# Modulated transformer block with two attention branches and routed expert feed-forward

A Trainium2 kernel in Tile, and a series of changes to it. Each change is traced through the code, then its result is given.

The first phase takes ten token tiles in the sequence ORDER: each is normalised, transposed on pe and multiplied by w_in as high and low float32r parts, and evac moves the PSUM results to SBUF, deferring the last tile's scaled writes as last_scaled. The PSUM pool psa serves three tags, "s", "x" and "m", with 3, 2 and 3 banks. The second phase interleaves q_up, ka_prep and the steps of prep_a, after which a Runner emits the attention units of the first branch with the preparation of later head pairs spread among them. The second attention branch, the output projection, routing and the experts follow. Tile derives every semaphore from tile accesses, and pools opened with reuse_waits="tile" hand their memory on tile by tile.

## The inputs

The reference program's inputs, by name, type and shape:

~~~text
x: float32 [1, 1024, 1024]
c: float32 [1, 1024]
ctx: float32 [1, 256, 1024]
c_ctx: float32 [1024]
w_mod: float32 [1, 1024, 6144]
b_mod: float32 [1, 6144]
norm_attn: float32 [1, 1024]
norm_ffn: float32 [1, 1024]
w_in: float32 [1, 1024, 1440]
sink: float32 [1, 8]
q_norm: float32 [1, 384]
kv_norm: float32 [1, 256]
w_q_up: float32 [1, 384, 768]
w_kv_up: float32 [1, 256, 1024]
w_out: float32 [1, 1024, 1024]
w_router: float32 [1, 1024, 16]
w_gate: float32 [1, 16, 1024, 512]
w_up: float32 [1, 16, 1024, 512]
w_down: float32 [1, 16, 512, 1024]
norm_final: float32 [1024]
~~~

## The kernel

This version passes the check below. Parts that the changes do not touch are left out, as marked.

~~~python
from contextlib import ExitStack
import numpy as np
import concourse.bass as bass
import concourse.tile as tile
from concourse import mybir
from concourse._compat import with_exitstack
from concourse.masks import make_identity
F32 = mybir.dt.float32
F32R = mybir.dt.float32r
BF = mybir.dt.bfloat16
I32 = mybir.dt.int32
AF = mybir.ActivationFunctionType
OP = mybir.AluOpType
AX = mybir.AxisListType
PSUM = bass.MemoryType.PSUM
DRAM = bass.MemoryType.DRAM
D = 1024
S = 1024
CL = 256
NT = 8
NCT = 2
NK = NT + NCT
WIN = 1440
HA = 8
HB = 8
SC_A = 0.125
SC_B = 96 ** -0.5
NE = 16
CAP = 128
DFF = 512
EPS = 1e-6
NEG = -1e30
def f32(ap):
    return ap.bitcast(F32)
def row(src, off, n, parts):
    return bass.AP(tensor=src.tensor, offset=src.offset + off, ap=[[0, parts], [1, n]])
@with_exitstack
def tile_backbone(ctx: ExitStack, tc, x, c, ctxt, c_ctx, w_mod, b_mod, norm_attn, norm_ffn, w_in,
# ... lines 39 to 47 left out
    class Pool:
        def __init__(self, name, side="left", space=None):
            kw = dict(name=name, bufs=1, side=side, reuse_waits="tile")
            if space is not None:
                kw["space"] = space
            self.g = tc.tile_pool(**kw)
            self.p = self.g.__enter__()
        def tile(self, shape, dt, name, bufs=1, tag=None):
            return self.p.tile(shape, dt, name=name, tag=tag or name, bufs=bufs)
        def close(self):
            self.g.__exit__(None, None, None)
# ... lines 59 to 61 left out
    pe = nc.tensor
    def copy(eng, o, i, scale=None):
        if eng is act:
            if scale is None:
                act.activation(o, i, AF.Copy)
            else:
                act.activation(o, i, AF.Copy, scale=scale)
        else:
            eng.tensor_copy(o, i)
    def split(hi_eng, lo_eng, hi, lo, src):
        copy(hi_eng, hi, src)
        lo_eng.tensor_sub(lo, src, f32(hi))
    dram = Pool("dram", space=DRAM)
    h2d = dram.tile([S, D + NE], F32, "h2d")
    accd = dram.tile([S, D], F32, "accd")
    mixd = [dram.tile([D, 512], F32, f"mixd{i}") for i in range(2)]
    rcd = dram.tile([HA + HB, S], F32, "rcd")
    mrd = dram.tile([1, 2 * D], F32, "mrd")
    modd = dram.tile([4, D], F32, "modd")
    con = Pool("con")
    ident = con.tile([128, 128], F32, "ident")
    make_identity(nc, ident)
    identb = con.tile([128, 128], BF, "identb")
    dve.tensor_copy(identb, ident)
    vc = con.tile([128, 21], F32, "vc")
    cs = con.tile([128, 2, 8], F32, "cs")
    vr = con.tile([21, 128], F32, "vr")
# ... lines 89 to 92 left out
    sinkb = con.tile([128, HA], F32, "sinkb")
    nc.sync.dma_start(out=sinkb, in_=row(sink, 0, HA, 128))
    sink8 = con.tile([128, HA], F32, "sink8")
    ones = con.tile([128, 128], F32, "ones")
    dve.memset(ones, 1.0)
    neghalf = con.tile([128, 1], F32, "neghalf")
    pool.memset(neghalf, -0.5)
    def rstd_of(p, ss, n):
        r = p.tile([128, 1], F32, "rstd", bufs=4)
        pool.tensor_scalar(r, ss, 1.0 / n, EPS, op0=OP.mult, op1=OP.add)
        pool.tensor_tensor(out=r, in0=r, in1=neghalf, op=OP.pow)
        return r
    p1b = Pool("p1b", side="right")
    ckv = p1b.tile([128, NK, 256], F32, "ckv")
    kr = p1b.tile([128, NK, 32], F32, "kr")
    rb = p1b.tile([128, NT, 64], F32, "rb")
    cjunk = p1b.tile([128, 256], F32, "cjunk")
    p1a = Pool("p1a", side="right")
    p1c = Pool("p1c", side="right")
    cq = p1c.tile([128, NT, 384], F32, "cq")
    ra = p1c.tile([128, NT, 128], F32, "ra")
    qa = p1a.tile([128, NT, 512], F32, "qa")
    ka = p1a.tile([128, NK, 128], F32, "ka")
    va = p1a.tile([128, NK, 128], F32, "va")
    mq = p1a.tile([128, 3, 128], F32, "mq")
    mlr = p1b.tile([128, 2, 128], BF, "mlr")
    ph1 = Pool("ph1")
    shb = ph1.tile([128, D], F32, "shb")
    scb = ph1.tile([128, D], F32, "scb")
# ... lines 122 to 124 left out
    def bank(tag, shape=(128, 512)):
        return psa.tile(list(shape), F32, tag, bufs={"s": 3, "x": 2, "m": 3}[tag])
# ... lines 127 to 137 left out
    c4 = con.tile([128, 2, 16], F32R, "c4")
# ... lines 139 to 141 left out
    bsel = con.tile([1, 4], F32, "bsel")
    dve.memset(bsel, 0.0)
    dve.memset(bsel[:, 0:2], 1.0)
    sel = con.tile([4, 2], F32, "sel")
    dve.tensor_add(sel, ident[:4, 0:2], ident[:4, 2:4])
    psm = [bank(t, (4, 512)) for t in ("s", "s", "s", "x")]
    xts = {}
    def load_x(t):
        xt = ph1.tile([128, D], F32, "xt", bufs=3)
        src = xr[t * 128:(t + 1) * 128] if t < NT else cr[(t - NT) * 128:(t - NT + 1) * 128]
        nc.sync.dma_start(out=xt, in_=src)
        xts[t] = xt
    rst = {}
    BIG = 4
    sjunk = ph1b.tile([128, D], BF, "sjunk")
    def stats(t):
        xt = xts[t]
        ss = ph1b.tile([128, 1], F32, "ss", bufs=3)
        act.activation(sjunk, xt, AF.Square, accum_out=ss)
        rst[t] = rstd_of(ph1b, ss, D)
    for n in range(4):
        pe.matmul(psm[n], bsel, brow[:, n * 512:(n + 1) * 512], start=True, stop=False)
    for k in range(8):
        wmh = wmp.tile([128, 2 * D], F32R, "wmh", bufs=2)
        wml = wmp.tile([128, 2 * D], F32R, "wml", bufs=2)
        for q in range(2):
            wm = wmp.tile([128, D], F32, "wm", bufs=6)
            nc.sync.dma_start(out=wm, in_=wmr[k * 128:(k + 1) * 128, q * D:(q + 1) * D])
            sl = slice(q * D, (q + 1) * D)
            split(act, dve, wmh[:, sl], wml[:, sl], wm)
            for w_ in (wmh, wml):
# ... lines 173 to 175 left out
    load_x(0)
    nc.sync.dma_start(out=scb, in_=row(norm_attn, 0, D, 128))
    def mod_finish():
        for n in (2, 0, 3, 1):
            copy((act, dve)[n // 2], mr[:, n * 512:(n + 1) * 512], psm[n])
        for n in range(2):
            for o in (D, 0):
                pb = bank("m")
                pe.matmul(pb, sel[:, 0:1].to_broadcast([4, 128]),
                          mr[:, o + n * 512:o + (n + 1) * 512], start=True, stop=True)
                sl = slice(n * 512, (n + 1) * 512)
                if o:
                    dve.scalar_tensor_tensor(scb[:, sl], pb, 1.0, scb[:, sl], op0=OP.add, op1=OP.mult)
                else:
                    act.activation(shb[:, sl], pb, AF.Copy)
            front(0, (n,))
    hT = {}
    def front(t, hs=None):
        if t not in rst:
            stats(t)
        xt, r = xts[t], rst[t]
        for sl in (slice(0, D),) if hs is None else [slice(512 * i, 512 * i + 512) for i in hs]:
            dve.scalar_tensor_tensor(xt[:, sl], xt[:, sl], r, scb[:, sl], op0=OP.mult, op1=OP.mult)
            (pool if hs is None else dve).tensor_add(xt[:, sl], xt[:, sl], shb[:, sl])
        hT[t] = xt
    def trans(t):
        h = hT[t]
        hb = ph1b.tile([128, 2, 8, 128], F32R, "hb", bufs=2)
        hh, hl = hb[:, 0], hb[:, 1]
        hT[t] = (h, hh, hl)
        for b in range(2):
            pt = bank("m").rearrange("p (a b) -> p a b", a=4)
            for j in range(4):
                kk = 4 * b + j
                pe.transpose(pt[:, j], h[:, kk * 128:(kk + 1) * 128], ident)
            split(act, dve, hh[:, 4 * b:4 * b + 4], hl[:, 4 * b:4 * b + 4], pt)
    def rope(dst, src, tab, w, nh, eng):
        n = w // 4
        t1 = ph1b.tile([128, 512], F32, "rt1")[:, :nh * w]
        t2 = ph1b.tile([128, 512], F32, "rt2")[:, :nh * w]
        s3 = src
        v = lambda a: a.rearrange("p (h w) -> p h w", w=w)
        dve.tensor_mul(v(t1), s3, tab[:, None, 0:w].to_broadcast([128, nh, w]))
        v5 = lambda a: a.rearrange("p h (a c n) -> p h a c n", a=2, c=2)
        s5 = v5(s3)
        t5 = v5(v(t2))
        sn = tab[:, w:2 * w].rearrange("p (a c n) -> p a c n", a=2, c=2)
        for cc in range(2):
            dve.tensor_mul(t5[:, :, :, cc], s5[:, :, :, 1 - cc],
                           sn[:, None, :, cc].to_broadcast([128, nh, 2, n]))
        eng.tensor_add(dst, v(t1), v(t2))
    ORDER = (0, 1, 2, 3, 4, 5, 6, 8, 9, 7)
    def proj(ts, hook=None, lag=0):
        pss = []
        for t in ts:
            lat = t < NT
            groups = [(0, 512), (512, 512), (1024, 416)] if lat else [(512, 256), (1152, 288)]
            pss.append((groups, [bank(g) for g in (("s", "s", "s") if ORDER.index(t) % 2 == 0 else ("x", "x", "m"))[:len(groups)]]))
        for s in range(8 + lag * (len(ts) - 1)):
            if hook is not None:
                hook(s, pss)
            for j, (t, (groups, ps)) in enumerate(zip(ts, pss)):
                k = s - j * lag
                if not 0 <= k < 8:
                    continue
                h, hh, hl = hT[t]
                for m, (st, mv) in enumerate(((hh, wih), (hh, wil), (hl, wih))):
                    for (o, n), p in zip(groups, ps):
                        pe.matmul(p[:, :n], st[:, k], mv[k][:, o:o + n], start=(k == 0 and m == 0),
                                  stop=(k == 7 and m == 2))
        return [ps for _, ps in pss]
    def evac(t, ps):
        lat = t < NT
        pl = ph1b if lat and t != ORDER[-1] else p1b
        kt = t + NCT if lat else t - NT
        pk = ps[1] if lat else ps[0]
        pz = ps[2] if lat else ps[1]
        act.activation(va[:, kt], pk[:, 128:256], AF.Copy)
        junk = ph1b.tile([128, 512], F32, "rt1") if lat else cjunk
        ss = pl.tile([128, 4], F32, "ss2", bufs=2)
        o = 128 if lat else 0
        act.activation(junk[:, 0:256], pz[:, o:o + 256], AF.Square, accum_out=ss[:, 0:1])
        rk = rstd_of(pl, ss[:, 0:1], 256)
        if lat:
            act.activation(junk[:, 0:256], pk[:, 256:512], AF.Square, accum_out=ss[:, 1:2])
            act.activation(junk[:, 256:384], pz[:, 0:128], AF.Square, accum_out=ss[:, 2:3])
            pool.tensor_add(ss[:, 3:4], ss[:, 1:2], ss[:, 2:3])
            rq = rstd_of(pl, ss[:, 3:4], 384)
        else:
            act.activation(ka[:, kt], pk[:, 0:128], AF.Copy)
            act.activation(kr[:, kt], pz[:, 256:288], AF.Copy)
        def scaled():
            if lat:
                act.activation(cq[:, t, 0:256], pk[:, 256:512], AF.Copy, scale=rq)
                act.activation(cq[:, t, 256:384], pz[:, 0:128], AF.Copy, scale=rq)
            act.activation(ckv[:, kt], pz[:, o:o + 256], AF.Copy, scale=rk)
        def ropes():
            if lat:
                rope(qa[:, t].rearrange("p (h w) -> p h w", w=64),
                     ps[0].rearrange("p (h w) -> p h w", w=64), ra[:, t], 64, 8, pool)
                rope(ka[:, kt].rearrange("p (h w) -> p h w", w=64),
                     pk[:, 0:128].rearrange("p (h w) -> p h w", w=64), ra[:, t], 64, 2, pool)
                rope(kr[:, kt].rearrange("p (h w) -> p h w", w=32),
                     pz[:, 384:416].rearrange("p (h w) -> p h w", w=32), rb[:, t], 32, 1, dve)
        if t == ORDER[-1]:
            ropes()
            return scaled
        scaled()
        ropes()
    wih, wil = [], []
    wst_ = {}
    HW = WIN // 2
    def win_load(i):
        k, q = divmod(i, 2)
        wst_[i] = ph1b.tile([128, 768], F32, "wst", bufs=BIG, tag="big")[:, :HW]
        nc.sync.dma_start(out=wst_[i], in_=winr[k * 128:(k + 1) * 128, q * HW:(q + 1) * HW])
    def win_split(k):
        h_ = phw.tile([128, WIN], F32R, f"wih{k}")
        l_ = phw.tile([128, WIN], F32R, f"wil{k}")
        for q in range(2):
            sl = slice(q * HW, (q + 1) * HW)
            split(act, pool if q or not k else dve, h_[:, sl], l_[:, sl], wst_.pop(2 * k + q))
        wih.append(h_)
        wil.append(l_)
    def late_consts():
        pool.memset(mq, 0.0)
        pool.affine_select(out=mq[:, 0], in_=mq[:, 0], pattern=[[1, 128]], compare_op=OP.is_ge, fill=NEG,
                           base=0, channel_multiplier=-1)
        pool.affine_select(out=mq[:, 2], in_=mq[:, 2], pattern=[[-1, 128]], compare_op=OP.is_ge, fill=NEG,
                           base=0, channel_multiplier=1)
        dve.tensor_copy(mlr[:, 0], mq[:, 2])
        dve.tensor_copy(mlr[:, 1], mq[:, 0])
        dve.tensor_scalar(sink8, sinkb, 1.0 / SC_A, None, op0=OP.mult)
    win_load(0)
    win_load(1)
# ... lines 311 to 325 left out
    LAG = 3
# ... lines 327 to 358 left out
    FR = {2: (4,), 3: (5,), 4: (6, 7), 5: (8,), 6: (9,)}
    def cq_pe(b, k):
        pt = bank("x" if b else "s")
        for j in range(4):
            pe.transpose(pt[:, j * 128:(j + 1) * 128], cq[:, 4 * b + j, k * 128:(k + 1) * 128], ident)
        return pt
    cq0 = []
    def step(t, k):
        i = ORDER.index(t)
        if k == 5 and i + 1 < NK:
            trans(ORDER[i + 1])
        if i + 1 == NK and k >= 5:
            cq0.append(cq_pe(0, k - 5))
    for t in ORDER[2:]:
# ... lines 373 to 382 left out
        if t == 6:
            wqf = []
            for k in range(3):
                w = ph1b.tile([128, 768], F32, "wqf", bufs=BIG, tag="big")
# ... lines 387 to 392 left out
    wqh = ph2.tile([128, 3, 768], F32R, "wqh")
    wql = ph2.tile([128, 3, 768], F32R, "wql")
    cqh = ph2.tile([128, 3, S], F32R, "cqh")
    cql = ph2.tile([128, 3, S], F32R, "cql")
    for k in range(3):
        split(act, dve, wqh[:, k], wql[:, k], wqf[k])
    def cq_split(b, k, pt):
        sl = slice(512 * b, 512 * b + 512)
        act.activation(cqh[:, k, sl], pt, AF.Copy, scale=vc[:, 16 + k:17 + k])
        dve.scalar_tensor_tensor(cql[:, k, sl], pt, vc[:, 16 + k:17 + k], f32(cqh[:, k, sl]),
                                 op0=OP.mult, op1=OP.subtract)
# ... lines 404 to 409 left out
    qb = qbp.tile([128, NT, 768], F32, "qb")
    pk = Pool("pk")
    def finish_steps(pl, h, ou, e8):
        st = {}
        hh = h if e8 is not None else HA + h
        def s0():
            l8 = pl.tile([128, 8], F32, "l8", bufs=3)
            nc.scalar.dma_start(out=l8, in_=ou[64:65, :])
            st["l"] = l8
        def s1():
# ... lines 420 to 424 left out
            r = pl.tile([64, S], F32, "rbc", bufs=1)
            nc.sync.dma_start(out=r, in_=rcd[hh:hh + 1].to_broadcast([64, S]))
            st["r"] = r
        def s2():
            for hf in range(2):
                sl = slice(512 * hf, 512 * hf + 512)
                pool.tensor_mul(ou[0:64, sl], ou[0:64, sl], st["r"][:, sl])
                nc.sync.dma_start(out=mixd[hf][hh * 64:(hh + 1) * 64, :], in_=ou[0:64, sl])
        return list(zip((1, 6, 13), (s0, s1, s2)))
    def finish_fast(pl, h, ou, hf):
# ... lines 435 to 437 left out
        def s0():
            pt = bank("m", (128, 4))
            for j in range(4):
                pe.matmul(pt[:, j:j + 1], ou[64:65, o + j * 128:o + (j + 1) * 128], ones[64:65, 0:1],
                          start=True, stop=True)
            st["l"] = pl.tile([128, 4], F32, "lf", bufs=2)
            dve.reciprocal(st["l"], pt)
        def s1():
            pt = bank("m", (64, 512))
            for j in range(4):
                pe.matmul(pt[:, j * 128:(j + 1) * 128], st["l"][:, j:j + 1].to_broadcast([128, 64]), ident,
                          start=True, stop=True)
            dve.tensor_mul(ou[0:64, o:o + 512], ou[0:64, o:o + 512], pt)
            (pool if hf else nc.sync).dma_start(out=mixd[hf][hh * 64:(hh + 1) * 64, :], in_=ou[0:64, o:o + 512])
        return list(zip((2, 3), (s0, s1)))
    class Runner:
        def __init__(self):
            self.at = {}
            self.u = 0
        def add(self, u, f):
            self.at.setdefault(u, []).append(f)
        def run(self, units, emit_s, emit_pv, la):
# ... lines 460 to 474 left out
    PB = [3, 5]
    def softmax_parts(pl, ps, n, scale):
        pf = pl.tile([128, 512], F32, "pf", bufs=PB[0])
        ph = pl.tile([128, 512], F32R, "ph", bufs=PB[1])
        lo = pl.tile([128, 512], F32R, "pl", bufs=PB[1])
        act.activation(ph[:, :n], ps[:, :n], AF.Exp, scale=scale)
        act.activation(pf[:, :n], ps[:, :n], AF.Exp, scale=scale)
        return pf, ph, lo
    kst = [pk.tile([128, NK * 128], F32R, f"ks{g}") for g in range(2)]
    k1t = [pk.tile([65, NK * 128], F32R, f"k1{g}") for g in range(2)]
    vah = pk.tile([128, NK, 2, 130], F32R, "vah")
    vas = va.rearrange("p t (g d) -> p t g d", g=2)
    def va_prep(t0, t1):
        dve.tensor_copy(vah[:, t0:t1, :, 0:64], vas[:, t0:t1])
        pool.tensor_sub(vah[:, t0:t1, :, 66:130], vas[:, t0:t1], f32(vah[:, t0:t1, :, 0:64]))
    KG = ((0, 2), (2, 6), (6, 10))
    def ka_prep(g, t0, t1):
        n = (t1 - t0) * 128
        pt = bank("m")
        for t in range(t0, t1):
            pe.transpose(pt[:, (t - t0) * 128:(t - t0 + 1) * 128], ka[:, t], ident)
        sl = slice(t0 * 128, t1 * 128)
        pg, other = slice(64 * g, 64 * g + 64), slice(64 - 64 * g, 128 - 64 * g)
        act.activation(kst[g][pg, sl], pt[pg, :n], AF.Copy)
        if g:
            dve.tensor_copy(kst[g][other, sl], f32(kst[g][pg, sl]))
        dve.tensor_sub(kst[g][64:128, sl], pt[pg, :n], f32(kst[g][pg, sl]))
    def k1_prep(g):
        act.activation(k1t[g][0:64, :], f32(kst[g][0:64, :]), AF.Copy)
        act.activation(k1t[g][64:65, :], ones[0:1, 0:1].to_broadcast([1, NK * 128]), AF.Copy)
    QA, E8 = {}, {}
    FK, FB = 2, 4
    B2U = 0
    def prep_a(pair):
        g = pair // 2
        hs = (2 * pair, 2 * pair + 1)
        steps = []
        q2, ql, mx, nm = {}, {}, {}, {}
        def alloc():
            for h in hs:
                q2[h] = pk.tile([128, S], F32R, "q2", bufs=4)
                ql[h] = pk.tile([65, S], F32R, "ql", bufs=4)
                QA[h] = (q2[h], ql[h])
                mx[h] = pk.tile([128, 8, 2], F32, "mx", bufs=4)
            nm["v"] = pk.tile([128, 16], F32, "nm", bufs=2)
        steps.append(alloc)
        pts = {}
        def tr(b):
            pt = pts[b] = bank("m")
            for j in range(4):
                pe.transpose(pt[:, j * 128:(j + 1) * 128],
                             qa[:, 4 * b + j, pair * 128:(pair + 1) * 128], ident)
            act.activation(q2[hs[0]][0:64, b * 512:(b + 1) * 512], pt[0:64], AF.Copy)
        def tr2(b):
            act.activation(q2[hs[1]][64:128, b * 512:(b + 1) * 512], pts[b][64:128], AF.Copy)
        def tr3(b):
            pt = pts.pop(b)
            sl = slice(b * 512, (b + 1) * 512)
            for i, h in enumerate(hs):
                u, v = slice(64 * i, 64 * i + 64), slice(64 - 64 * i, 128 - 64 * i)
                dve.tensor_sub(ql[h][0:64, sl], pt[u], f32(q2[h][u, sl]))
                copy(dve if pair else act, q2[h][v, sl], f32(q2[h][u, sl]))
        steps += [lambda: tr(0), lambda: tr2(0), lambda: tr3(0), lambda: tr(1), lambda: tr2(1), lambda: tr3(1), lambda: None]
        def mxc(h, t):
            pm = bank("m").rearrange("p (a b) -> p a b", a=2)
            for j in range(2):
                pe.matmul(pm[:, j], q2[h][0:64, (t + j) * 128:(t + j + 1) * 128], kst[g][0:64, 0:256],
                          start=True, stop=True)
            dve.tensor_reduce(out=mx[h][:, t:t + 2, 0], in_=pm, axis=AX.X, op=OP.max)
        def mxb(h, t):
            j0, j1 = max(t - 1, 0), min(t + 2, NT)
            n = (j1 - j0) * 128
            pm = bank("m")
            pe.matmul(pm[:, :n], q2[h][0:64, t * 128:(t + 1) * 128],
                      kst[g][0:64, (NCT + j0) * 128:(NCT + j1) * 128], start=True, stop=True)
            junk = pk.tile([128, 384], F32, "mjunk")
            mo = j0 - (t - 1)
            dve.tensor_tensor_reduce(out=junk[:, :n], in0=pm[:, :n],
                                     in1=mq[:, mo:mo + (j1 - j0)].rearrange("p a b -> p (a b)"),
                                     scale=1.0, scalar=-3e38, op0=OP.add, op1=OP.max,
                                     accum_out=mx[h][:, t, 1:2])
        for h in hs:
            for t in range(0, NT, 2):
                steps.append(lambda h=h, t=t: (mxc(h, t), mxb(h, t)))
                steps.append(lambda h=h, t=t: mxb(h, t + 1))
        def fin():
            for i, h in enumerate(hs):
                v = nm["v"][:, 8 * i:8 * i + 8]
                dve.tensor_max(v, mx[h][:, :, 0], mx[h][:, :, 1])
                dve.tensor_scalar(v, v, sink8[:, h:h + 1], -1.0, op0=OP.max, op1=OP.mult)
        def fin2():
            pt = bank("m")
            pe.transpose(pt[:16, :128], nm["v"], ident)
            rr = pk.tile([16, 128], F32R, "rr", bufs=2)
            act.activation(rr, pt[:16, :128], AF.Copy)
            for i, h in enumerate(hs):
                pool.dma_start(out=ql[h][64:65, :], in_=rr[8 * i:8 * i + 8, :])
                E8[h] = pk.tile([128, 8], F32, "e8", bufs=6)
                nc.sync.dma_start(out=E8[h], in_=f32(rr[8 * i:8 * i + 8, :]))
        def fin3():
            for h in hs:
                act.activation(E8[h], E8[h], AF.Exp, scale=SC_A, bias=sinkb[:, h:h + 1])
        steps += [fin, lambda: None, fin2, lambda: None, lambda: None, fin3]
        return steps
    units = []
    for h in range(HA):
        for hf in range(2):
            lst = [(0, 512 * hf, 512 * hf + 512, None)]
            for j in range(NT):
                b0, b1 = max(j - 1, 4 * hf), min(j + 1, 4 * hf + 3)
                if b0 <= b1:
                    lst.append((NCT + j, b0 * 128, (b1 + 1) * 128, j))
            lst.append((1, 512 * hf, 512 * hf + 512, None))
            for i, (kc, q0, q1, j) in enumerate(lst):
                units.append((h, hf, kc, q0, q1, j, i == 0, i == len(lst) - 1))
    R = Runner()
    per_pair = len(units) // 4
    def q_up(t, g):
        pq = bank("s")
        for k in range(3):
            for m, (st, mv) in enumerate(((cqh, wqh), (cqh, wql), (cql, wqh))):
                pe.matmul(pq[:, :384], st[:, k, t * 128:(t + 1) * 128], mv[:, k, g * 384:(g + 1) * 384],
                          start=(k == 0 and m == 0), stop=(k == 2 and m == 2))
        d3 = qb[:, t, g * 384:(g + 1) * 384].rearrange("p (h w) -> p h w", w=96)
        act.activation(d3, pq[:, :384].rearrange("p (h w) -> p h w", w=96), AF.Copy)
        r3 = d3[:, :, 64:96]
        t1 = ph2.tile([128, 4, 32], F32, "t1", bufs=2)
        t2 = ph2.tile([128, 4, 32], F32, "t2", bufs=2)
        pool.tensor_mul(t1, r3, rb[:, t, None, 0:32].to_broadcast([128, 4, 32]))
        v5 = lambda a: a.rearrange("p h (a c n) -> p h a c n", a=2, c=2)
        sn = rb[:, t, 32:64].rearrange("p (a c n) -> p a c n", a=2, c=2)
        for cc in range(2):
            pool.tensor_mul(v5(t2)[:, :, :, cc], v5(r3)[:, :, :, 1 - cc],
                            sn[:, None, :, cc].to_broadcast([128, 4, 2, 8]))
        pool.tensor_add(r3, t1, t2)
    sa = prep_a(0)
    Q = [lambda t=t, g=g: q_up(t, g) for t in range(NT) for g in range(2)]
    KA = [lambda t0=t0, t1=t1: ka_prep(0, t0, t1) for t0, t1 in KG]
    for f in (sa[0], Q[0], KA[0], KA[1], Q[1], last_scaled, sa[1], Q[2], sa[2], sa[3], KA[2], Q[3], sa[4], Q[4], sa[5], sa[6]):
        f()
    sa = sa[7:]
    fill = Q[5:]
    for i in range(3):
        fill.insert(2 * i, lambda k=i: cq_split(1, k, cq_pe(1, k)))
    fill.insert(8, lambda: dve.tensor_copy(vah[:, :, :, 64], ones[:, 0:2 * NK].rearrange("p (a b) -> p a b", b=2)))
    for i, t in enumerate((0, 5)):
        fill.insert(7 + 2 * i, lambda t=t: va_prep(t, t + 5))
    fill.insert(10, lambda: k1_prep(0))
    late_ = [lambda t0=t0, t1=t1: ka_prep(1, t0, t1) for t0, t1 in KG] + [lambda: k1_prep(1)]
    for i, f in enumerate(late_):
        fill.insert(len(fill) - 3 + i, f)
    seq = []
    nf, ns = len(fill) - FK, len(sa)
    for i in range(max(nf, ns)):
        seq += fill[i * nf // ns:(i + 1) * nf // ns] if i < ns else []
        seq += sa[i:i + 1]
    for f in seq + fill[nf:]:
        f()
    ph2.close()
    p1c.close()
    def mod_rest(jj, macc, wtile, u0, du):
        pend = []
        def init():
            for j in range(2):
                pool.memset(macc[j], 0.0)
                nc.sync.dma_start(out=macc[j][0:1], in_=row(b_mod, (2 + jj + j) * D, D, 1))
        def load(k):
            w = wtile()
            nc.sync.dma_start(out=w, in_=wmr[k * 128:(k + 1) * 128, (2 + jj) * D:(4 + jj) * D])
            pend.append((k, w))
        def accum(j):
            k, w = pend[0]
            dve.scalar_tensor_tensor(macc[j], w[:, j], cs[:, 0, k:k + 1], macc[j], op0=OP.mult, op1=OP.add)
            if j == 1:
                pend.pop(0)
        def red(j, n):
            pb = bank("m", (1, 512))
            pe.matmul(pb, ones[:, 0:1], macc[j][:, n * 512:(n + 1) * 512], start=True, stop=True)
            act.activation(macc[j][0:1, n * 512:(n + 1) * 512], pb, AF.Copy)
        R.add(u0, init)
        for k in range(8):
            R.add(u0 + du * k, lambda k=k: load(k))
            for j in range(2):
                R.add(u0 + du * k + (1 + j) * (du // 2) + du // 2, lambda j=j: accum(j))
        for j in range(2):
            for n in range(2):
                R.add(u0 + 9 * du + 2 + 2 * (2 * j + n), lambda j=j, n=n: red(j, n))
            R.add(u0 + 9 * du + 10 + 2 * j, lambda j=j: nc.sync.dma_start(out=modd[jj + j:jj + j + 1, :], in_=macc[j][0:1]))
    pa = Pool("pa")
    mod_rest(0, [pa.tile([128, D], F32, f"macc{j}") for j in range(2)], lambda: pa.tile([128, 2, D], F32, "wm2", bufs=2), 2, 10)
    for pr in range(1, 4):
        steps = prep_a(pr)
        base = (pr - 1) * per_pair
        for i, f in enumerate(steps):
            R.add(max(base - 2, 1) + i * (per_pair - 2) // len(steps), f)
    xo = {}
    OU = {}
    def s_a(u, un):
        h, hf, kc, q0, q1, j, first, last = un
        g = h // 4
        q2, ql = QA[h]
        n = q1 - q0
        ps = bank("s")
        ks = slice(kc * 128, (kc + 1) * 128)
        masks = []
        if j is not None:
            for m, b in ((0, j + 1), (1, j - 1)):
                if q0 <= b * 128 < q1:
                    masks.append((m, b * 128 - q0))
        pe.matmul(ps[:, :n], kst[g][:, ks], q2[:, q0:q1], start=True, stop=False)
        pe.matmul(ps[:, :n], k1t[g][:, ks], ql[:, q0:q1], start=False, stop=not masks)
        for i, (m, o) in enumerate(masks):
            pe.matmul(ps[:, o:o + 128], identb, mlr[:, m], start=False, stop=i == len(masks) - 1)
        pf, ph, lo = softmax_parts(pa, ps, n, SC_A)
        return ph, lo, lambda: (dve if u % 2 else pool).tensor_sub(lo[:, :n], pf[:, :n], f32(ph[:, :n]))
    def pv_a(u, un, pp):
# ... lines 691 to 694 left out
        if first:
            xo[h, hf] = bank("x", (65, 512))
        xx = xo[h, hf]
        o = q0 - 512 * hf
# ... lines 699 to 701 left out
        if last:
            if hf == 0:
                OU[h] = pa.tile([65, S], F32, "ou", bufs=2)
            act.activation(OU[h][:, 512 * hf:512 * hf + 512], xx, AF.Copy)
            if hf == 1:
                for d, f in (finish_steps(pa, h, OU[h], E8[h])):
                    R.add(R.u + d, f)
    TG = ((0, 4), (4, 8), (8, 10))
    B2 = {}
    def open_b2():
        p1a.close()
        B2["p"] = ph2 = Pool("ph2b", side="right")
        B2["w"] = pa.tile([128, 2, D], F32, "wm2", bufs=2)
        nc.sync.dma_start(out=B2["w"], in_=w_kv_up.rearrange("l (k p) e -> p (l k) e", p=128))
        for n, w in (("cvh", NK * 128), ("cvl", NK * 128), ("wkh", 512), ("wkl", 512), ("wvh", 512), ("wvl", 512)):
            B2[n] = ph2.tile([128, 2, w], F32R, n)
    def ckv_trans(t0, t1, k):
        n = (t1 - t0) * 128
        sl = slice(t0 * 128, t1 * 128)
# ... lines 721 to 726 left out
    def wkv_split(k, a):
        w4 = B2["w"][:, k].rearrange("p (h a d) -> p h a d", a=2, d=64)
        v3 = lambda x: x[:, k].rearrange("p (h d) -> p h d", d=64)
        split(act, pool, v3(B2["wvh" if a else "wkh"]), v3(B2["wvl" if a else "wkl"]), w4[:, :, a])
# ... lines 731 to 741 left out
    kn = pbk.tile([128, 4, NK * 128], F32, "kn")
    vb = pbk.tile([128, NK, 512], F32, "vb")
    khs = [pbk.tile([97, NK * 128], F32R, f"kh{i}") for i in range(2)]
    kls = [pbk.tile([96, NK * 128], F32R, f"kl{i}") for i in range(2)]
    pbq = Pool("pbq")
    def kr_trans(t0, t1):
        n = (t1 - t0) * 128
        sl = slice(t0 * 128, t1 * 128)
        pt = bank("s")
        for t in range(t0, t1):
            pe.transpose(pt[:32, (t - t0) * 128:(t - t0 + 1) * 128], kr[:, t], ident)
        split(act, dve, khs[0][64:96, sl], kls[0][64:96, sl], pt[:32, :n])
    def kr_copy():
        pool.tensor_copy(khs[1][64:96, :], f32(khs[0][64:96, :]))
        pool.tensor_copy(kls[1][64:96, :], f32(kls[0][64:96, :]))
    def kn_mm(pr, t0, t1):
        n = (t1 - t0) * 128
        sl = slice(t0 * 128, t1 * 128)
# ... lines 760 to 765 left out
    def v_mm(t):
        pt = bank("x")
        for k in range(2):
            for m, (st, mv) in enumerate(((cvh, wvh), (cvh, wvl), (cvl, wvh))):
                pe.matmul(pt, st[:, k, t * 128:(t + 1) * 128], mv[:, k], start=(k == 0 and m == 0),
                          stop=(k == 1 and m == 2))
        (act.copy if t % 2 else dve.tensor_copy)(vb[:, t], pt)
# ... lines 773 to 778 left out
    vh = [pbq.tile([128, NK, 130], F32R, f"vh{i}") for i in range(2)]
    for i in range(2):
        dve.tensor_copy(vh[i][:, :, 64], ones[:, 0:NK])
    QB = {}
    def prep_b(h):
# ... lines 784 to 786 left out
        def kprep():
# ... lines 788 to 791 left out
            else:
                scr = pbq.tile([128, NK * 128], F32R, "scr")
# ... lines 794 to 796 left out
        def vprep():
            src = vb[:, :, h * 64:(h + 1) * 64]
            dve.tensor_copy(vv[:, :, 0:64], src)
            pool.tensor_sub(vv[:, :, 66:130], src, f32(vv[:, :, 0:64]))
        def alloc():
            st["q"] = pbq.tile([97, S], F32R, "qh", bufs=2)
            st["l"] = pbq.tile([96, S], F32R, "ql", bufs=2)
            QB[h] = (st["q"], st["l"], kh, kl, vv)
            st["m"] = pbq.tile([128, 8, 3], F32, "mx", bufs=2)
        def tr(b):
            pt = bank("m")
            for j in range(4):
                pe.transpose(pt[:96, j * 128:(j + 1) * 128], qb[:, 4 * b + j, h * 96:(h + 1) * 96], ident)
            sl = slice(b * 512, (b + 1) * 512)
            act.activation(st["q"][0:96, sl], pt[:96], AF.Copy)
            dve.tensor_sub(st["l"][:, sl], pt[:96], f32(st["q"][0:96, sl]))
        def mxp(t, j):
            pm = bank("m")
            pe.matmul(pm, st["q"][0:96, t * 128:(t + 1) * 128], kh[0:96, j * 512:(j + 1) * 512],
                      start=True, stop=True)
            dve.tensor_reduce(out=st["m"][:, t, j:j + 1], in_=pm, axis=AX.X, op=OP.max)
        def mxq(t):
            pm = bank("m").rearrange("p (a b) -> p a b", a=2)
            for j in range(2):
                pe.matmul(pm[:, j], st["q"][0:96, (t + j) * 128:(t + j + 1) * 128], kh[0:96, 1024:1280],
                          start=True, stop=True)
            dve.tensor_reduce(out=st["m"][:, t:t + 2, 2], in_=pm, axis=AX.X, op=OP.max)
        def fin():
            nm = pbq.tile([128, 8], F32, "nm", bufs=2)
            dve.tensor_reduce(out=nm, in_=st["m"], axis=AX.X, op=OP.max)
            dve.tensor_scalar(nm, nm, -1.0, None, op0=OP.mult)
            st["nm"] = nm
        def fin2():
            nm = st["nm"]
            pt = bank("m")
            pe.transpose(pt[:8, :128], nm, ident)
            rr = pbq.tile([8, 128], F32R, "rr", bufs=2)
            act.activation(rr, pt[:8, :128], AF.Copy)
            pool.dma_start(out=st["q"][96:97, :], in_=rr)
# ... lines 836 to 865 left out
    gab, shf, scf, gfb = (cst.tile([128, D], F32, n) for n in ("gab", "shf", "scf", "gfb"))
# ... lines 867 to 874 left out
    def stage():
        n = slots.pop(0)
        slots.append(n)
        return (wms if n < 4 else wms2 if n < 6 else wms3).tile([128, 2, D], F32, f"wst{n}")
    def load_wo(k):
        w = stage()
        nc.sync.dma_start(out=w, in_=w_out.rearrange("l (k p) e -> p (l k) e", p=128)[:, k:k + 2])
        wof[k], wof[k + 1] = w[:, 0], w[:, 1]
# ... lines 883 to 898 left out
    def pv_b(u, un, pp):
# ... lines 900 to 908 left out
        if last:
            if hf == 0:
                OU[h] = pbt.tile([65, S], F32, "ou", bufs=2)
# ... lines 912 to 929 left out
    affp = mod.tile([128, NT, 32], F32, "aff")
    pool.memset(affp, 0.0)
    aff = affp[:, :, 0:NE]
    srt = [mod.tile([128, 128], F32, f"srt{i}") for i in range(5)]
    thr1 = mod.tile([32, 1], F32, "thr1")
    BIG = 4096.0
    onesb = mod.tile([128, 128], BF, "onesb")
    pool.memset(onesb, 1.0)
    tri = mod.tile([128, 128], BF, "tri")
    pool.affine_select(out=tri, in_=onesb, pattern=[[1, 128]], compare_op=OP.is_gt, fill=0.0, base=0,
                       channel_multiplier=-1)
    slot = mod.tile([128, CAP], F32, "slot")
    pool.iota(slot, pattern=[[1, CAP]], base=0, channel_multiplier=0, allow_small_or_imprecise_dtypes=True)
    pool.tensor_scalar(slot, slot, -BIG, None, op0=OP.add)
    tv = mod.tile([128, NT, 2], BF, "tv")
# ... lines 945 to 949 left out
    MX, MS, OS = {}, {}, {}
    def load_mix(g):
        m = po1.tile([128, 8, 256], F32, "mix", bufs=2)
# ... lines 953 to 958 left out
        for t in (2 * g, 2 * g + 1):
            xt = po.tile([128, D], F32, "xres", bufs=4)
# ... lines 961 to 963 left out
    def msplit(t):
        m = MX[t // 2][0]
        mh = po1.tile([128, 8, 128], F32R, "mixh", bufs=2)
        ml = po1.tile([128, 8, 128], F32R, "mixl", bufs=2)
# ... lines 968 to 971 left out
    def mix7():
        m, _, src = MX[0]
        nc.sync.dma_start(out=m[:, 7:8], in_=src[:, 7:8])
    def msplit7():
        mh, ml, m, sl = MS[0]
        split(act, dve, mh[:, 7:8], ml[:, 7:8], m[:, 7:8, sl])
    wow = []
    def wo_split(k):
        a = po1.tile([128, D], F32R, f"woh{k}")
        b = po1.tile([128, D], F32R, f"wol{k}")
        split(act, dve, a, b, wof[k])
        wow.append((a, b))
# ... lines 984 to 988 left out
    nfb = po.tile([128, D + NE], F32, "h2", bufs=3)[:, :D]
# ... lines 990 to 992 left out
    wrf = po.tile([128, 8, NE], F32, "wrf")
# ... lines 994 to 998 left out
    def omm(t, k0, k1, ns=(0, 1)):
        mh, ml = MS[t][:2]
        if k0 == 0 and ns[0] == 0:
            OS[t] = [pso.tile([128, 512], F32, "o", bufs=4) for _ in range(2)]
# ... lines 1003 to 1008 left out
    OE = {}
    def oev(t, ns=(0, 1)):
# ... lines 1011 to 1013 left out
        if ns[0] == 0:
            OE[t] = (po.tile([128, 2], F32, "ss", bufs=2), po.tile([128, D + NE], F32, "h2", bufs=3))
# ... lines 1016 to 1032 left out
    TH = {}
    def otr(t, b):
        if b == 0:
            TH[t] = po.tile([128, 8, 128], F32, "th", bufs=2)
        pt = pso.tile([128, 512], F32, "t", bufs=2)
# ... lines 1038 to 1041 left out
    TK = []
# ... lines 1043 to 1045 left out
        def rnd(r):
            o = ls[:, 8 * r:8 * r + 8]
            dve.max(out=o, in_=w)
            if r < CAP // 8 - 1:
                dve.match_replace(out=w, in_to_replace=o, in_values=w, imm_value=-1.0)
        def shift(src, lv):
            if lv == 0:
                dve.tensor_copy(sh[0:32], src[32:64])
                dve.tensor_copy(sh[64:96], src[96:128])
            else:
                dve.tensor_copy(sh[0:32], src[64:96])
        def first(src, n):
            dve.tensor_max(za[:n], src[:n], sh[:n, ::-1])
        def stage_(src, out_, n, d):
            v = lambda x: x[:n].rearrange("p (b c d) -> p b c d", c=2, d=d)
            i, o = v(src), v(out_)
            dve.tensor_max(o[:, :, 0], i[:, :, 0], i[:, :, 1])
            dve.tensor_tensor(out=o[:, :, 1], in0=i[:, :, 0], in1=i[:, :, 1], op=OP.min)
# ... lines 1064 to 1077 left out
    top0 = mod.tile([32, 128], F32, "top0")
    def tk_run(n):
        for _ in range(min(n, len(TK))):
            TK.pop(0)()
    PR = {}
    def rout(t, k0, k1):
        if k0 == 0:
            PR[t] = pso.tile([128, NE], F32, "r", bufs=1)
        for k in range(k0, k1):
            pe.matmul(PR[t], TH[t][:, k], wrf[:, k], start=(k == 0), stop=(k == 7))
    def soft(t):
        h2 = OS.pop(t)
        pr = PR.pop(t)
        lg = po.tile([128, NE], F32, "lg", bufs=2)
        nm = po.tile([128, 2], F32, "nm", bufs=2)
# ... lines 1093 to 1099 left out
    def aft(g):
        pt = pso.tile([128, 128], F32, "q", bufs=1)
        pe.transpose(pt, affp[:, 4 * g:4 * g + 4].rearrange("p a b -> p (a b)"), ident)
        act.activation(srt[0], pt, AF.Copy)
        topk(g)
# ... lines 1105 to 1128 left out
    def w_split(i):
# ... lines 1130 to 1132 left out
        hi = wmoe.tile([128, 2, 512], F32R, "wh", bufs=RING)
        lo = wmoe.tile([128, 2, 512], F32R, "wl", bufs=RING)
# ... lines 1135 to 1137 left out
    LD, LS, RING, NX = 12, 5, 6, 6
# ... lines 1139 to 1190 left out
    pth = psx.tile([128, NE], F32, "t", bufs=2)
    pe.transpose(pth, thr1[:NE, 0:1].to_broadcast([NE, 128]), ident[:NE, :NE])
    ge = pm.tile([128, 2, NT, NE], BF, "ge")
# ... lines 1194 to 1196 left out
    pp = psx.tile([128, 2, NT, NE], F32, "a", bufs=2)
# ... lines 1198 to 1204 left out
    pos = pm.tile([128, 2, NT, NE], F32, "pos")
# ... lines 1206 to 1208 left out
    XG, IDX, XT, VAL, OH = {}, {}, {}, {}, {}
    def onehot(e):
        if e % 2 == 0:
            OH[e // 2] = pm.tile([128, NT, 2, CAP], BF, "oh")
        dve.tensor_tensor(out=OH[e // 2][:, :, e % 2], in0=slot[:, None, :].to_broadcast([128, NT, CAP]),
                          in1=pos[:, 0, :, e:e + 1].to_broadcast([128, NT, CAP]), op=OP.is_equal)
    def pick(e, n):
        o = e % 2
        pi = psx.tile([2, 512], F32, "t", bufs=2)[:, :n * CAP]
# ... lines 1218 to 1220 left out
        i2 = pm.tile([2, 256], F32, "i2")[:, :n * CAP]
        act.activation(i2, pi, AF.Copy)
        return i2
    def pick2(e, n, i2):
        pj = psx.tile([128, 4], F32, "t", bufs=2)
        for j in range(n):
            pe.matmul(pj[:, j:j + 1], i2[:, j * CAP:(j + 1) * CAP], ones[0:2, 0:1], start=True, stop=True)
        ix = pm.tile([128, 2], I32, "ix", bufs=9)
# ... lines 1229 to 1231 left out
    def gather(e):
        xg = pm.tile([128, D + NE], F32, "xg", bufs=2)
        pool.indirect_dma_start(out=xg, out_offset=None, in_=h2d[:, :],
                                in_offset=bass.IndirectOffsetOnAxis(ap=IDX[e], axis=0))
        XG[e] = xg
    def tx(e):
        xg = XG.pop(e)
        th = pm.tile([128, 8, 128], F32R, "xh", bufs=2)
        tl = pm.tile([128, 8, 128], F32R, "xl", bufs=2)
        xk = xg[:, :D].rearrange("s (p k) -> s k p", k=8)
        for b in range(2):
            pt = psx.tile([128, 512], F32, "t", bufs=2)
# ... lines 1244 to 1247 left out
        VAL[e] = pm.tile([128, 1], F32, "val", bufs=3)
# ... lines 1249 to 1251 left out
    def gu_step(i, e, k):
        th, tl = XT[e]
        if k == 0:
            acc[e] = (psx.tile([128, 512], F32, "a", bufs=2), psx.tile([128, 512], F32, "u", bufs=2))
# ... lines 1256 to 1268 left out
    def h_trans(e):
        hh = GU.pop(e).rearrange("s (p k) -> s k p", k=4)
        pt = psx.tile([128, 512], F32, "t", bufs=2)
        for j in range(4):
            pe.transpose(pt[:, j * 128:(j + 1) * 128], hh[:, j], ident)
        if e < NE - 1:
            th = pm.tile([128, 4, 128], F32R, "hth", bufs=1)
            tl = pm.tile([128, 4, 128], F32R, "htl", bufs=1)
        else:
            xl = pm.tile([128, 8, 128], F32R, "xl", bufs=2)
# ... lines 1279 to 1281 left out
    LATE = (NE - 2, NE - 1)
    def pair(au):
        return [psx.tile([128, 512], F32, tg, bufs=2 if au else 1) for tg in ("au" if au else ("y0", "y1"))]
    def late(t, j):
        if j == 0:
            PF[t] = pair(t % 3)
        for n in range(2):
            for m in range(2):
                pe.matmul(PF[t][n], OT[LATE[j]][:, t], Y[LATE[j]][m][:, n], start=(j == 0 and m == 0),
                          stop=(j == 1 and m == 1))
    PF = {}
    def d_step(i, e, k):
# ... lines 1294 to 1301 left out
        if k == 3:
# ... lines 1303 to 1309 left out
            if e in LATE:
                yh = wmoe.tile([128, 2, 512], F32R, "wh", bufs=RING)
                yl = wmoe.tile([128, 2, 512], F32R, "wl", bufs=RING)
# ... lines 1313 to 1322 left out
    OT = {}
    def oh_trans(e, b):
        if b == 0:
            OT[e] = pm.tile([128, 8, 128], F32R, "xh", bufs=2)
        ot = OT[e]
        if True:
            pt = psx.tile([128, 512], F32, "t", bufs=2)
# ... lines 1330 to 1388 left out
    FS = {}
# ... lines 1390 to 1403 left out
    for t in range(NT):
# ... lines 1405 to 1409 left out
        ss = pm.tile([128, 2], F32, "fss", bufs=4)
# ... lines 1411 to 1441 left out
_INS = ["x", "c", "ctx", "c_ctx", "w_mod", "b_mod", "norm_attn", "norm_ffn", "w_in", "sink", "q_norm",
        "kv_norm", "w_q_up", "w_kv_up", "w_out", "w_router", "w_gate", "w_up", "w_down", "norm_final"]
def kernel(**inputs):
# ... lines 1445 to 1448 left out
    def add(name, a):
        a = np.ascontiguousarray(a)
        arrays[f"in_{name}_dram"] = a
        args.append(nc.dram_tensor(f"in_{name}_dram", a.shape, mybir.dt.from_np(a.dtype),
                                   kind="ExternalInput").ap())
# ... lines 1454 to 1457 left out
    args.append(nc.dram_tensor("out_0_dram", (1, S, D), F32, kind="ExternalOutput").ap())
# ... lines 1459 to 1463 left out
~~~

## The check

Each version is built for the chip and then run in the instruction-level simulator with its race detector on. The run must end, and the outputs must be finite and agree with the reference within bounds. A version can fail by a data race (a PSUM bank conflict among them), a semaphore race, a deadlock, NaN or inf, wrong values, a read of memory that it has not written, or a refusal by the build. The simulator fills memory that was never written with NaN and refuses most reads of bytes that still belong to an earlier tile. Tile gives a tile its slot at its first write; tiles of one tag take their slots in the order in which the code first writes them, while other ready work may be reordered; a deadlock over slots is found when the kernel is built.

## Change 1, to the kernel above

This one passes the check and is taken as given; some later changes start from it.

~~~diff
--- before.py
+++ after.py
@@ -533,7 +533,7 @@
             for i, h in enumerate(hs):
                 u, v = slice(64 * i, 64 * i + 64), slice(64 - 64 * i, 128 - 64 * i)
                 dve.tensor_sub(ql[h][0:64, sl], pt[u], f32(q2[h][u, sl]))
-                copy(dve if pair else act, q2[h][v, sl], f32(q2[h][u, sl]))
+                dve.tensor_copy(q2[h][v, sl], f32(q2[h][u, sl]))
         steps += [lambda: tr(0), lambda: tr2(0), lambda: tr3(0), lambda: tr(1), lambda: tr2(1), lambda: tr3(1), lambda: None]
         def mxc(h, t):
             pm = bank("m").rearrange("p (a b) -> p a b", a=2)
@@ -610,7 +610,7 @@
     sa = prep_a(0)
     Q = [lambda t=t, g=g: q_up(t, g) for t in range(NT) for g in range(2)]
     KA = [lambda t0=t0, t1=t1: ka_prep(0, t0, t1) for t0, t1 in KG]
-    for f in (sa[0], Q[0], KA[0], KA[1], Q[1], last_scaled, sa[1], Q[2], sa[2], sa[3], KA[2], Q[3], sa[4], Q[4], sa[5], sa[6]):
+    for f in (sa[0], Q[0], KA[0], KA[1], sa[1], Q[1], sa[2], Q[2], last_scaled, sa[3], KA[2], Q[3], sa[4], Q[4], sa[5], sa[6]):
         f()
     sa = sa[7:]
     fill = Q[5:]
@@ -619,10 +619,8 @@
     fill.insert(8, lambda: dve.tensor_copy(vah[:, :, :, 64], ones[:, 0:2 * NK].rearrange("p (a b) -> p a b", b=2)))
     for i, t in enumerate((0, 5)):
         fill.insert(7 + 2 * i, lambda t=t: va_prep(t, t + 5))
-    fill.insert(10, lambda: k1_prep(0))
-    late_ = [lambda t0=t0, t1=t1: ka_prep(1, t0, t1) for t0, t1 in KG] + [lambda: k1_prep(1)]
-    for i, f in enumerate(late_):
-        fill.insert(len(fill) - 3 + i, f)
+    for i, f in enumerate([lambda: k1_prep(0)] + [lambda t0=t0, t1=t1: ka_prep(1, t0, t1) for t0, t1 in KG] + [lambda: k1_prep(1)]):
+        fill.insert(8 + 2 * i, f)
     seq = []
     nf, ns = len(fill) - FK, len(sa)
     for i in range(max(nf, ns)):
@@ -666,7 +664,7 @@
         steps = prep_a(pr)
         base = (pr - 1) * per_pair
         for i, f in enumerate(steps):
-            R.add(max(base - 2, 1) + i * (per_pair - 2) // len(steps), f)
+            R.add(max(base - 2, 0) + i * (per_pair - 2) // len(steps), f)
     xo = {}
     OU = {}
     def s_a(u, un):
~~~

## Change 2, on top of change 1

~~~diff
--- before.py
+++ after.py
@@ -610,7 +610,7 @@
     sa = prep_a(0)
     Q = [lambda t=t, g=g: q_up(t, g) for t in range(NT) for g in range(2)]
     KA = [lambda t0=t0, t1=t1: ka_prep(0, t0, t1) for t0, t1 in KG]
-    for f in (sa[0], Q[0], KA[0], KA[1], sa[1], Q[1], sa[2], Q[2], last_scaled, sa[3], KA[2], Q[3], sa[4], Q[4], sa[5], sa[6]):
+    for f in (sa[0], Q[0], KA[0], KA[1], Q[1], last_scaled, sa[1], Q[2], sa[2], sa[3], KA[2], Q[3], sa[4], Q[4], sa[5], sa[6]):
         f()
     sa = sa[7:]
     fill = Q[5:]
~~~

The change reorders the opening list of the second phase so that Q[1] and last_scaled come before sa[1], leaving the later fill order alone. Two things are to be checked: whether the "m" bank that last_scaled reads is released in time for tr(0)'s first write, and whether the "m" tile in pts[0] stays valid through tr2(0) and tr3(0) as KA[2] claims its bank.

`last_scaled` reads `pz`, tile 7's "m" bank, and `pk`, an "x" bank, with `rk` and `rq` from p1b, since `t != ORDER[-1]` is false for tile 7. All four are produced in instructions that precede the tuple, and `last_scaled` reads nothing of `tr(0)`. The three "m" banks belong to `pz`, `KA[0]` and `KA[1]`. Each KA bank goes free after one act copy into `kst[0]` and one `dve.tensor_sub`; `pz` goes free after `last_scaled`. `tr(0)` is the fourth user, all readers of the three banks come before it, and with `rk` and `rq` in p1b no KA copy waits for bytes that `last_scaled` still reads, so it gets a slot.

`pts[0]` is filled by four transposes and read by act in `tr(0)`, by act in `tr2(0)` and by two `dve.tensor_sub` in `tr3(0)`. Between `sa[1]` and `sa[3]` the tuple has only `Q[2]` and `sa[2]`, and `q_up` takes `bank("s")`. `KA[2]` comes after `sa[3]`. Its bank is one of the two others, or that of `pts[0]` once all four reads are done, so no transpose of `KA[2]` lands on unread data.

Verdict: it passes the check.

Result: the version passed the check.

## Change 3, on top of change 1

~~~diff
--- before.py
+++ after.py
@@ -260,7 +260,7 @@
             act.activation(junk[:, 0:256], pk[:, 256:512], AF.Square, accum_out=ss[:, 1:2])
             act.activation(junk[:, 256:384], pz[:, 0:128], AF.Square, accum_out=ss[:, 2:3])
             pool.tensor_add(ss[:, 3:4], ss[:, 1:2], ss[:, 2:3])
-            rq = rstd_of(pl, ss[:, 3:4], 384)
+            rq = rstd_of(ph1b, ss[:, 3:4], 384)
         else:
             act.activation(ka[:, kt], pk[:, 0:128], AF.Copy)
             act.activation(kr[:, kt], pz[:, 256:288], AF.Copy)
~~~

The change allocates rq from ph1b for every latent tile, while rk and "ss2" still come from pl. Two things are to be checked: whether the ph1b tile behind the last tile's rq remains allocated and intact until last_scaled reads it, and whether the "rstd" ring of ph1b can give that rq a slot without displacing a value still to be read.

`rq` of tile 7 becomes an "rstd" tile of ph1b; `rk` and "ss2" stay in p1b. The printed tiles of p1b, p1a, p1c, ph2, qb and pk need 196,256 bytes a partition, and ph1b's "sjunk", "hb", "rt1", "rt2" and "big" need 34,816. Together that is 231,072, more than the 229,376 of SBUF, so bytes of ph1b go to this phase's tiles. `reuse_waits="tile"` keeps a first write on `rq`'s bytes back until `last_scaled` has read `rq`.

The "rstd" ring has four slots, `evac(6)` had finished with its pair in `scaled()`, and `front` had read the values that `stats` puts in the same ring, so `rq` displaces nothing.

The tuple of the version it starts from runs `KA[0]`, `KA[1]`, then `sa[1]`, which is `tr(0)`, with `last_scaled` four entries later. `pz` of tile 7 holds one of three "m" banks for `last_scaled`. The KA banks wait for the act copies into `kst[0]`, the copies for the release of `rq`, and the release for `last_scaled`. That read, later in the code on act, whose instructions `tc.manual_schedule()` keeps in written order, is ordered behind the copies. `tr(0)` needs a fourth bank, and none of the three can come free.

Verdict: it deadlocks.

Result: the version deadlocked.

~~~text
DeadlockException: Deadlock detected!
Tile m_1749 (needed by I-1750, InstMatmult from kernel.py::525) is waiting for a slot of tag 'm' (without tag= or offset=, a tile's tag is its name) of pool 'psa' (bufs=3); all of that tag's slots are held by m_1560, m_1737, m_1742.
If the tiles on a line above must be live at the same time, raise bufs= for their tag or give some of them another tag.
  line 1457, in kernel: with tile.TileContext(nc) as tc:
~~~

## Change 4, to the kernel above

~~~diff
--- before.py
+++ after.py
@@ -246,7 +246,7 @@
         return [ps for _, ps in pss]
     def evac(t, ps):
         lat = t < NT
-        pl = ph1b if lat and t != ORDER[-1] else p1b
+        pl = ph1b if lat else p1b
         kt = t + NCT if lat else t - NT
         pk = ps[1] if lat else ps[0]
         pz = ps[2] if lat else ps[1]
@@ -260,7 +260,9 @@
             act.activation(junk[:, 0:256], pk[:, 256:512], AF.Square, accum_out=ss[:, 1:2])
             act.activation(junk[:, 256:384], pz[:, 0:128], AF.Square, accum_out=ss[:, 2:3])
             pool.tensor_add(ss[:, 3:4], ss[:, 1:2], ss[:, 2:3])
-            rq = rstd_of(pl, ss[:, 3:4], 384)
+            rq = rstd_of(ph1b, ss[:, 3:4], 384)
+            act.activation(cq[:, t, 0:256], pk[:, 256:512], AF.Copy, scale=rq)
+            act.activation(cq[:, t, 256:384], pz[:, 0:128], AF.Copy, scale=rq)
         else:
             act.activation(ka[:, kt], pk[:, 0:128], AF.Copy)
             act.activation(kr[:, kt], pz[:, 256:288], AF.Copy)
~~~

The change takes all latent statistics in evac from ph1b and writes cq[:, t] there directly, with scaled still writing cq and ckv afterwards. Two things are to be checked: whether the ph1b tiles behind rk and rq remain allocated and intact until last_scaled reads them, and whether both writes of cq[:, t] store the same values before cq_pe transposes them.

`rk` and `rq` of tile 7 are "rstd" tiles of ph1b, and the new writes in evac are not their last readers: `scaled`, returned as `last_scaled`, reads `rk` and, once more, `rq`. The printed tiles of p1b, p1a, p1c, ph2, qb and pk take 196,256 bytes a partition and ph1b's large tags 34,816, together 231,072 against 229,376 in SBUF. Bytes of ph1b are therefore reused in this phase, and `reuse_waits="tile"` holds a first write there until `last_scaled` is done.

Both writes of `cq[:, t]` copy the same slices of `pk` and `pz` with the same `rq`, and `cq_pe(1, k)` stands after `last_scaled`. The values agree.

The early write does not free `pz`, because `last_scaled` reads it again, so one of three "m" banks stays held. `KA[0]` and `KA[1]` hold the others until act copies them into `kst[0]` and dve subtracts. The copies wait for the release of `rk` and `rq`, the release for `last_scaled`, and `last_scaled`, behind the copies in act's written order under `tc.manual_schedule()`, for them. `tr(0)` asks for a fourth bank, and the build finds no slot that can be released.

Verdict: it deadlocks.

Result: the version deadlocked.

~~~text
DeadlockException: Deadlock detected!
Tile m_1785 (needed by I-1786, InstMatmult from kernel.py::527) is waiting for a slot of tag 'm' (without tag= or offset=, a tile's tag is its name) of pool 'psa' (bufs=3); all of that tag's slots are held by m_1574, m_1753, m_1758.
If the tiles on a line above must be live at the same time, raise bufs= for their tag or give some of them another tag.
  line 1461, in kernel: with tile.TileContext(nc) as tc:
~~~
